# A change to a kernel

A Trainium2 kernel in raw Bass. Each change is traced through the code before it is run; then its result is given, and at the end why.

## The inputs

From the reference program:

~~~python
D_MODEL = 1024
BATCH = 1
SEQ = 512
DEPTH = 2
GRID_W = 64
CTX_LEN = 256
N_EVEN = (DEPTH + 1) // 2
N_ODD = DEPTH // 2
MLA_HEADS = 8
MLA_Q_RANK = 384
MLA_KV_RANK = 256
MLA_NOPE = 64
MLA_ROPE = 32
MLA_V = 64
MLA_QK = MLA_NOPE + MLA_ROPE
GQA_HEADS = 8
GQA_KV_HEADS = 2
GQA_DIM = 64
EVEN_SPLITS = (MLA_Q_RANK, MLA_KV_RANK, MLA_ROPE, GQA_HEADS * GQA_DIM,
               GQA_KV_HEADS * GQA_DIM, GQA_KV_HEADS * GQA_DIM)
EVEN_IN = sum(EVEN_SPLITS)
EVEN_MIX = MLA_HEADS * MLA_V + GQA_HEADS * GQA_DIM
MLSTM_HEADS = 8
MLSTM_QK = 64
MLSTM_V = 128
MLSTM_CONV = 3
MLSTM_CHUNK = 64
ODD_SPLITS = (2 * MLSTM_HEADS * MLSTM_QK, MLSTM_HEADS * MLSTM_V, MLSTM_HEADS * MLSTM_V, 4 * MLSTM_HEADS)
ODD_IN = sum(ODD_SPLITS)
D_FF = 2816
FFN_CONV = 3
Q_BLOCK = 128
ROPE_THETA = 10000.0
EPS = 1e-6
HEAD_DIM = 64
ATTN_HEADS = 8
KV_HEADS = 2
Q_PER_KV = ATTN_HEADS // KV_HEADS
ATTN_WIDTH = ATTN_HEADS * HEAD_DIM
KV_WIDTH = KV_HEADS * HEAD_DIM
WINDOW = 128
BLOCK = 128
def setup_inputs(seed=0):
    out = dict(first_inputs(seed))
    for name, value in second_inputs(seed + 1).items():
        if name != "x":
            out[name + "_2"] = value
    return out
def setup_inputs(seed=0):
    import zlib
    import numpy as np
    out = dict(_drawn_inputs(seed))
    spreads = {}
    factors = {'norm1_g': 4.199,
     'norm2_g': 2.668,
     'ffn_conv_b': 8.0,
     'mla_qa_g': 8.0,
     'mla_w_qb': 2.957,
     'mla_kva_g': 8.0,
     'mla_q_g': 8.0,
     'mla_k_g': 8.0,
     'gqa_q_g': 8.0,
     'gqa_k_g': 8.0,
     'ml_conv_b': 40.434,
     'ml_out_g': 6.998,
     'b_mod_2': 3.332,
     'g_post_2': 8.046,
     'sink_2': 24.367,
     'conv_b_2': 8.0}
    for name, (base, spread) in spreads.items():
        noise = np.random.default_rng([zlib.crc32(name.encode()), seed]).standard_normal(out[name].shape)
        drawn = base * np.exp(spread * noise) if base else spread * noise
        out[name] = __import__('jax').numpy.asarray(drawn.astype(out[name].dtype))
    for name, factor in factors.items():
        out[name] = (out[name] * factor).astype(out[name].dtype)
    return out
~~~

## The kernel

This version passes the check below. Parts that the changes do not touch are left out, as marked.

~~~python
from contextlib import ExitStack
import numpy as np
import concourse.bass as bass
from concourse import mybir
F32 = mybir.dt.float32
F32R = mybir.dt.float32r
ALU = mybir.AluOpType
AF = mybir.ActivationFunctionType
AX = mybir.AxisListType.X
P = 128
D = 1024
KD = D // P
CTX, LAT = 256, 512
TOK = CTX + LAT
HEADS = 8
FF = 2816
FT = FF // P
GROUPS = [(0, 6), (6, 12), (12, 18), (18, 22)]
# ... lines 19 to 24 left out
PARAMS = {}
_n = 0
for _name, _w in (
# ... lines 28 to 30 left out
    ("out_g", HEADS), ("pre_g", 2 * KD), ("post_g", 2 * KD), ("sink", 2 * HEADS),
    ("sc_w", 2 * 3 * 2), ("sc_b", 2 * 2), ("sel", 2),
):
# ... lines 34 to 39 stand in the diff
        self.m = sum(c[1] for c in cols)
        self.t0 = more.pop("t0", 0)
        self.more = more
        self.n = None
        self.sq = None
        self.pair = None
def stream(jobs):
    return ("jobs", jobs)
# ... lines 48 to 53 stand in the diff
        out.append(j)
        if i % every == every - 1:
            out += extra[:per]
            extra = extra[per:]
    return out + extra
def ffn_jobs(layer, t0):
    out = []
    for g, (a, b) in enumerate(GROUPS):
        for i in range(a, b):
            out.append(Job("gate", "ffn_w_up", layer, KD, [(i * P, P)], t0=t0, i=i, g=g, at=i - a))
            out.append(Job("val", "ffn_w_up", layer, KD, [(FF + i * P, P)], t0=t0, i=i, g=g, at=i - a))
        for m in range(KD):
            out.append(Job("addx", "ffn_w_down", layer, b - a, [(m * P, P)], row=a * P, t0=t0, col=m,
                           blk=layer, gate=40, rhs="hid", step=("down", layer, g, m)))
    return out
def plan():
    ph = []
# ... lines 71 to 73 left out
    even = [Job("krope", "att_w_in", 0, KD, [(None, 64), (640, 32)])]
# ... lines 75 to 79 left out
    even = [Job("qk", "att_w_in", 0, KD, [(base + j * 64, 64), (base + (j + 4) * 64, 64)], dst="GQ", at=j,
# ... lines 81 to 85 left out
    even = [Job("qk", "mla_w_qb", 0, 3, [(h * 96, 96)], dst="MQ", at=h, g="mq_g", norm="ONES", dim=96,
# ... lines 87 to 90 left out
    ph.append(stream(mixed(even, ada_jobs("ada_w", 0, 0, 28, 48), 1)))
    ph.append(("attn", "even"))
    rows = [(0, 512)] + [(512 + h * 64, 64) for j in range(4) for h in (j, j + 4)]
# ... lines 94 to 100 stand in the diff
               which=r) for r in range(2)]
    odd += [Job("mlqk", "ml_w_in", 0, KD, [(i * P, P)], i=i, t0=CTX if i < 4 else 0) for i in range(8)]
    odd += [Job("tokmaj", "ml_w_in", 0, KD, [(D + i * P, P)], dst="MV", at=i, width=D, rhs="h") for i in range(8)]
    odd += [Job("osig", "ml_w_in", 0, KD, [(2 * D + i * P, P)], i=i, t0=CTX) for i in range(8)]
    ph.append(stream(odd))
    ph.append(("mlstm",))
    ph.append(stream([Job("addx", "ml_w_out", 0, KD, [(m * P, P)], col=m, blk=1, gate=16, rhs="hl", t0=CTX,
# ... lines 108 to 114 stand in the diff
        s = [Job("qk", "w_in_2", l, KD, [(j * 64, 64), ((j + 4) * 64, 64)], dst="SQT", at=j, scale=0.125, rope="G",
                 t0=t0) for j in range(4)]
        s += [Job("qk", "w_in_2", l, KD, [(512, P)], dst="SK", at=0, scale=1.0, rope="G")]
# ... lines 118 to 133 left out
    return ph
def summed(j):
    return j.kind == "kh" or (j.kind == "qk" and "norm" in j.more)
# ... lines 137 to 156 stand in the diff
            emit(1, mains[-2])
        if len(mains) >= 3:
            emit(2, mains[-3])
    if group:
        emit(1, group)
    for j in mains[-2:]:
# ... lines 163 to 191 stand in the diff
    return [(0, 0, LAT)] if t0 else [(0, CTX, TOK), (1, 0, CTX)]
def segs(t0):
    return [(0, 0, LAT)] if t0 else [(1, 0, CTX), (0, CTX, TOK)]
class Steps:
    def __init__(self):
        self.at, self.known, self.sems = {}, False, {}
# ... lines 198 to 200 left out
class Engine:
    def __init__(self, eng, name, steps):
        self.eng, self.name, self.steps = eng, name, steps
        self.count = 0
        self.seen = {}
    def wait_ge(self, sem, value):
        if value > self.seen.get(id(sem), 0):
            self.eng.wait_ge(sem, value)
            self.seen[id(sem)] = value
    def own(self):
        return self.steps.sems[self.name], self.count
    def mark(self, *key):
        self.count += 1
        self.also(*key)
        return self.steps.sems[self.name], 1
    def also(self, *key):
        if key:
            self.steps.at[key] = (self.name, self.count)
def build_program(nc, dram, step):
    phases, jobs = numbered()
# ... lines 221 to 223 left out
    def sb(name, shape, off, dt=F32):
        return nc.alloc_sbuf_tensor_at(name, shape, dt, offset=base + int(off * kb))
# ... lines 226 to 236 left out
    CONST = sb("CONST", [P, 7, P], 199)
    IDENT, ONES, BLK64, ROTG, ROTM, GE, LE = (CONST[:, i, :] for i in range(7))
    PAR = sb("PAR", [P, NPARAM], 202.5)
    MOD = sb("MOD", [P, 288], 202.5 + (NPARAM * 4 + 31) // 32 / 32)
# ... lines 241 to 243 left out
    CVF = sb("CVF", [P, 2, KD, 2], rest + 0.3125)
# ... lines 245 to 248 left out
    SINKR = sb("SINKR", [P, 4, 2 * HEADS + 2], rest + 1.6875, F32R)
    SINKF = sb("SINKF", [P, 4, 2 * HEADS + 2], rest + 1.6875 + 0.28125)
# ... lines 251 to 256 stand in the diff
    GQ = sb("GQ", [P, 4, TOK], 155)
    GK = sb("GK", [P, 1, TOK], 167)
    VG = sb("VG", [P, 6, P], 170)
    MQ = sb("MQ", [96, HEADS, TOK], 24)
# ... lines 261 to 275 left out
    MV = sb("MV", [P, 6, HEADS, P + 1], 124)
# ... lines 277 to 293 left out
    FTT = sb("FTT", [P, 2, TOK], 116)
# ... lines 295 to 300 left out
    pairs = [ctx.enter_context(nc.psum_tensor(f"pair{i}", [P, D], F32)) for i in range(3)]
    side = [ctx.enter_context(nc.psum_tensor(f"side{i}", [P, LAT], F32)) for i in range(2)]
    def sem(name):
        return ctx.enter_context(nc.semaphore(name))
    step.sems = {n: sem(n) for n in ("pe_done", "act_done", "dve_done", "pool_done")}
    w_loaded = [sem(f"w_loaded{i}") for i in range(NRING)]
    consts_loaded = sem("consts_loaded")
# ... lines 308 to 319 stand in the diff
    def par2(name, p=P):
        return PAR[0:p, PARAMS[name]:PARAMS[name] + 2]
    def vrow(j):
        return T[j.alt] if j.layer == 0 and j.src in ("att_w_in", "mla_w_kvb") else T[2 + j.alt]
    def modcol(blk):
        return [0, 96, 192, 240][blk]
# ... lines 326 to 330 left out
    def attn_pairs(which):
        pairs_of = []
        def pair(**kw):
            kw["b"], kw["r"] = len(pairs_of) // 2, len(pairs_of) % 2
            kw["nt"] = kw["L"] // P
            kw["wide"] = kw["L"] + (kw["sink"] is not None)
            pairs_of.append(kw)
        if which == "even":
            for hp in range(HEADS // 2):
                for qt in range(6):
                    L = CTX if qt < 2 else TOK
                    pair(q=[MQ[:, 2 * hp + s, qt * P:qt * P + P] for s in range(2)], L=L, mask=None, sink=None, split=False,
                         k=[(0, L, [MK[:, 2 * hp + s, 0:L] for s in range(2)])], out=(hp, qt),
                         v=[[VM[:, i, (2 * hp + s) * 64:(2 * hp + s) * 64 + 64] for i in range(L // P)] for s in range(2)])
            for qt in range(6):
                L = CTX if qt < 2 else TOK
                for j in range(4):
                    pair(q=[GQ[64 * s:64 * s + 64, j, qt * P:qt * P + P] for s in range(2)], L=L, mask=None, sink=None, split=True,
                         k=[(0, L, [GK[64 * s:64 * s + 64, 0, 0:L] for s in range(2)])], out=(j, qt),
                         v=[[VG[:, i, 64 * s:64 * s + 64] for i in range(L // P)] for s in range(2)])
        else:
            l = int(which[3])
            t0 = 0 if l == 0 else CTX
            for qt in range(t0 // P, 6):
                beside = [i for i in (qt - 1, qt + 1) if 2 <= i < 6] if qt >= 2 else []
                own = [qt] if qt >= 2 else []
                tiles = beside + [0, 1] + own
                n = len(beside) * P
                ks, mask = [], None
                if own:
                    first = [1 if i < qt else 2 for i in beside]
                    mask = BAND[:, first[0]:first[-1] + 1, :]
                    ks.append((0, n, [SK[64 * s:64 * s + 64, 0, beside[0] * P:beside[-1] * P + P].rearrange("p (t x) -> p t x", x=P)[:, 0::2, :] for s in range(2)]))
                ks.append((n, CTX, [SK[64 * s:64 * s + 64, 0, 0:CTX] for s in range(2)]))
                if own:
                    ks.append((n + CTX, P, [SK[64 * s:64 * s + 64, 0, qt * P:qt * P + P] for s in range(2)]))
                for j in range(4):
                    c = l * HEADS + j
                    sinks = [SINKR[:, 3, c + 4 * s:c + 4 * s + 2] for s in range(2)]
                    pair(q=[SQT[64 * s:64 * s + 64, j, qt * P - t0:qt * P - t0 + P] for s in range(2)], k=ks, L=len(tiles) * P,
                         mask=mask, sink=sinks, split=True, out=(j, qt),
                         v=[[SV[:, i, 64 * s:64 * s + 64] for i in tiles] for s in range(2)])
        return pairs_of
# ... lines 374 to 386 left out
        nc.scalar.activation(dst, src, AF.Ln, bias=EPSC[0:n, :], scale=1.0 / dim).then_inc(*act.mark(*(key + ("ln",))))
        act.wait_ge(*act.own())
        nc.scalar.activation(dst, dst, AF.Exp, scale=-0.5).then_inc(*act.mark(*(key)))
# ... lines 390 to 550 left out
        free[0] = free[1] = [("mixed", n), ("weighed", n - 1, 1)]
        free[2] = [("decay", n, d) for d in range(2)]
# ... lines 553 to 607 left out
    def gate_rows_dve(dve, V, part):
        TT, STT, TS = V.tensor_tensor, V.scalar_tensor_tensor, V.tensor_scalar
# ... lines 610 to 663 left out
    def mlstm_dve(dve, V):
        TT, STT, TS = V.tensor_tensor, V.scalar_tensor_tensor, V.tensor_scalar
# ... lines 666 to 678 left out
        def chain(i):
            dve.wait_ge(*step("rbread"))
            for n in range(3):
                for d in range(2):
                    j = state_from(d)[n]
                    to = j + 1 if d == 0 else j - 1
# ... lines 685 to 730 left out
        def scale(h):
# ... lines 732 to 737 left out
        def gate(h):
            dve.wait_ge(*step("mt", h))
            STT(OS[:, h, :], side[1][:, :], par("out_g", h), OS[:, h, :], ALU.mult, ALU.mult).then_inc(*dve.mark("hmul", h))
        def low(h):
            dve.wait_ge(*step("hhi", h))
            dve.wait_ge(*step("mt", h))
            TT(LL[:, h, :], OS[:, h, :], LH[:, h, :].bitcast(F32), ALU.subtract).then_inc(*dve.mark("hmix", h))
# ... lines 745 to 758 left out
    def _(eng):
        pe = Engine(eng, "pe_done", step)
        free = {}
        uses = [0]
        mm = nc.tensor.matmul
        state = {"hready": [], "first": False, "columns": False, "low": False}
        def take(bank):
# ... lines 766 to 777 stand in the diff
                    strip = side[1][32 * k:32 * k + 32, half * 2 * P:half * 2 * P + 2 * P]
                    ins = mm(strip, CVP[:, round * 4 + k, :], RAW[:, s, k * j.m:(k + 1) * j.m],
                             start=round == 0, stop=round == 1, tile_position=(0, 32 * k))
# ... lines 781 to 790 left out
            src = j.more.get("rhs", "h")
# ... lines 792 to 800 left out
            for c, e in tokens or [(c, min(n, c + 512)) for c in range(0, n, 512)]:
                for k in range(j.k):
                    pe_wait_rhs(j, src, k + lo, j.t0 + c, j.t0 + e)
# ... lines 804 to 821 left out
        def sums(sq, ones, n, rows, key, wait):
# ... lines 823 to 827 left out
            ins.then_inc(*pe.mark(*key))
        def sums_of(s, first, last, key):
            mm(sum_psum(s), ONES, first, start=True, stop=False)
            mm(sum_psum(s), ONES, last, start=False, stop=True).then_inc(*pe.mark(*key))
# ... lines 832 to 843 left out
        for p in phases:
            if p[0] == "cvec":
                pe.wait_ge(consts_loaded, 16 * 4)
            elif p[0] == "jobs":
# ... lines 848 to 854 stand in the diff
                    if stage == 0 and normed and j is held[0]:
                        job(j, [(512, TOK), (CTX, 512)], last=False)
                    elif stage == 0 and normed and j is held[1]:
# ... lines 858 to 860 left out
                    elif stage == 0:
# ... lines 862 to 865 left out
                        if state["low"]:
# ... lines 867 to 870 left out
                            low_sums("ckv", [(0, side[0][:, :]), (LAT, side[1][:, 0:CTX])])
                            free[2] = [("lrstd", "cq", "ln")]
                            free["side0"] = free["side1"] = [("lrstd", "ckv", "ln")]
# ... lines 874 to 879 stand in the diff
                            pe.wait_ge(*step("arow", *key))
                            for f in range(4):
                                ins = mm(pairs[2][:, 2 * f:2 * f + 2], AR[key[0] > 0][:, f * P:f * P + P], par2("sel"), start=True, stop=True)
                            ins.then_inc(*pe.mark("acol", *key))
# ... lines 884 to 923 left out
            elif p[0] == "attn":
# ... lines 925 to 933 left out
                def scores(p):
# ... lines 935 to 941 left out
                    last = [None, None]
# ... lines 943 to 989 left out
                def pv(b, half):
# ... lines 991 to 1020 left out
            elif p[0] == "fourier":
# ... lines 1022 to 1036 left out
                for f in range(2):
# ... lines 1038 to 1043 left out
                    def half(cs, at, n, tiles, table, first):
# ... lines 1045 to 1077 left out
    @block.scalar
    def _(eng):
        act = Engine(eng, "act_done", step)
# ... lines 1081 to 1089 stand in the diff
            act.wait_ge(w_loaded[j.n % NRING], 16 * (j.n // NRING + 1))
            c = j.k * j.m
            act.wait_ge(*act.own())
            nc.scalar.copy(WH[:, j.n % NRING, 0:c], RAW[:, j.n % NRING, 0:c]).then_inc(*act.mark("hi", j.n))
        def epilogue(j, pr):
# ... lines 1095 to 1108 stand in the diff
                A(ring_of[m["dst"]][:, m["at"], 0:n], ps, AF.Identity).then_inc(*act.mark("psum_read", j.n))
            elif j.kind == "silu":
                act.wait_ge(*step("mm", j.n))
                act.wait_ge(*act.own())
                A(ring_of[m["dst"]][:, m["at"], 0:n], ps, AF.Silu).then_inc(*act.mark("psum_read", j.n))
            elif j.kind == "krope":
# ... lines 1115 to 1118 left out
                A(KR[0:96, :], pairs[pr][0:96, 0:TOK], AF.Copy, scale=1.0).then_inc(*act.mark("psum_read", j.n))
            elif j.kind == "tokmaj":
# ... lines 1121 to 1123 left out
                A(vrow(j), pairs[pr][:, 0:TOK], AF.Copy, scale=1.0).then_inc(*act.mark("vrow", j.n))
# ... lines 1125 to 1127 left out
            elif j.kind == "qk":
                act.wait_ge(*step("mm", j.n))
                if "norm" in m:
# ... lines 1131 to 1133 left out
                    A(T[j.alt][0:j.m, :], pairs[pr][0:j.m, 0:TOK], AF.Square).then_inc(*act.mark("sq", j.n))
# ... lines 1135 to 1204 left out
        def square(q, k, col=None):
# ... lines 1206 to 1213 left out
            for s, a, b in lat_first(q["t0"]):
                if col and not (s and col.t0):
                    act.wait_ge(*step("xcol", col.n, s))
                A(T[1][:, a:b], X[:, k, q["t0"] + a:q["t0"] + b], AF.Square).then_inc(*act.mark("nsq", q["id"], s, k))
# ... lines 1218 to 1230 left out
        uses = [0]
        for pi, p in enumerate(phases):
# ... lines 1233 to 1235 left out
            if p[0] == "cvec":
                act.wait_ge(*act.own())
                A(CVF[:].rearrange("p b k s -> p (b k s)"), PAR[:, 0:4 * KD], AF.Silu).then_inc(*act.mark("csilu"))
                act.wait_ge(*step("eps"))
                nc.scalar.preload_act_table_set(LN_EXP)
                for _ in range(AHEAD):
                    split()
# ... lines 1243 to 1252 stand in the diff
                            if j.src == "ffn_w_down" and k == 0:
                                act.wait_ge(*step("hidr", j.layer, FT - 1))
# ... lines 1255 to 1268 left out
            elif p[0] == "norm":
                q = p[1]
                t0, n = q["t0"], TOK - q["t0"]
                late = q["id"] == "s1"
                def root(s, a, b):
                    act.wait_ge(*step("nss", q["id"], s))
                    ln_exp(act, T[3][:, a:b], sum_psum(s), D, ("nrstd", q["id"], s))
                if not late:
                    act.wait_ge(*step("xready", q["id"]))
# ... lines 1278 to 1395 left out
            elif p[0] == "reload":
                act.wait_ge(*step("xctx_free"))
                act.wait_ge(*step("nmul", "b1", 1, KD - 1))
                act.eng.dma_start(X[:, :, 0:CTX], dram["ctx2"]).then_inc(ctx_reloaded, 16)
    @block.vector
    def _(eng):
        dve = Engine(eng, "dve_done", step)
        V = nc.vector
        TT, STT, TS = V.tensor_tensor, V.scalar_tensor_tensor, V.tensor_scalar
# ... lines 1405 to 1413 stand in the diff
            dve.wait_ge(*step("hi", j.n))
            c = j.k * j.m
            dve.wait_ge(*dve.own())
            TT(WL[:, j.n % NRING, 0:c], RAW[:, j.n % NRING, 0:c], WH[:, j.n % NRING, 0:c].bitcast(F32), ALU.subtract).then_inc(*dve.mark("lo", j.n))
        def place_c(b):
            dve.wait_ge(*dve.own())
            V.memset(CVP[:], 0.0).then_inc(*dve.mark())
            dve.wait_ge(*step("csilu"))
            dve.wait_ge(*dve.own())
            V.tensor_copy(CVP[:, :, 0:2], CVF[:, b]).then_inc(*dve.mark("cvec", b))
        def sink_parts():
            c = PARAMS["sink"]
            left = PAR[:, c:c + 2 * HEADS]
            for n in range(2):
                V.tensor_copy(SINKR[:, n, 0:2 * HEADS], left).then_inc(*dve.mark())
                dve.wait_ge(*dve.own())
                TT(SINKF[:, n, 0:2 * HEADS], left, SINKR[:, n, 0:2 * HEADS].bitcast(F32), ALU.subtract).then_inc(*dve.mark())
                left = SINKF[:, n, 0:2 * HEADS]
                if n == 0:
                    TS(SINKF[:, 2, 0:2 * HEADS], SINKR[:, 0, 0:2 * HEADS].bitcast(F32), IDENT[:, 0:1], None, ALU.mult).then_inc(*dve.mark())
                dve.wait_ge(*dve.own())
            STT(SINKF[:, 3, 0:2 * HEADS], SINKR[:, 1, 0:2 * HEADS].bitcast(F32), IDENT[:, 1:2], SINKF[:, 2, 0:2 * HEADS], ALU.mult, ALU.add).then_inc(*dve.mark())
            dve.wait_ge(*dve.own())
            V.memset(SINKF[:, 3, 2 * HEADS:2 * HEADS + 2], 0.0).then_inc(*dve.mark())
            STT(SINKR[:, 3, 0:2 * HEADS], SINKF[:, 1, 0:2 * HEADS], IDENT[:, 2:3], SINKF[:, 3, 0:2 * HEADS], ALU.mult, ALU.add).then_inc(*dve.mark())
# ... lines 1439 to 1447 left out
        def epilogue(j, pr):
# ... lines 1449 to 1499 left out
            elif j.kind == "gc":
                dve.wait_ge(*step("psum_read", j.n))
                dve.wait_ge(*dve.own())
                TT(Y[:, m["at"], 0:n], Y[:, m["at"], 0:n], T[m["at"]][:, 0:n], ALU.mult).then_inc(*dve.mark("ydone", j.layer, m["at"]))
            elif j.kind == "yout":
                i = m["col"]
                dve.wait_ge(*step("ysq", j.layer, i))
                if i == 0:
                    V.tensor_copy(T[2][:, 0:n], T[0][:, 0:n]).then_inc(*dve.mark("pacc", j.layer, 0))
                elif i < KD - 1:
                    dve.wait_ge(*dve.own())
                    TT(T[2][:, 0:n], T[2][:, 0:n], T[i % 2][:, 0:n], ALU.add).then_inc(*dve.mark("pacc", j.layer, i))
        def accumulate(q, k):
# ... lines 1513 to 1515 left out
            dve.wait_ge(*step("nsq", q["id"], k))
            if k:
                dve.wait_ge(*dve.own())
                TT(T[2][:, 0:n], T[2][:, 0:n], T[k % 2][:, 0:n], ALU.add).then_inc(*dve.mark("nacc", q["id"], k))
        def add_post(l, k, s, a, b):
            t0 = 0 if l == 0 else CTX
            x = X[:, k, t0 + a:t0 + b]
            STT(YB[:, k, a:b], YB[:, k, a:b], PAB[:, s, k:k + 1], T[3][:, a:b], ALU.mult, ALU.mult).then_inc(*dve.mark())
            dve.wait_ge(*dve.own())
# ... lines 1525 to 1530 stand in the diff
                b = PARAMS["ada_b"] + blk * 48 if blk < 2 else PARAMS["mod_b"] + (blk - 2) * 24
                dve.wait_ge(*step("acol", blk, g))
                for s in range(2):
                    dve.wait_ge(*dve.own())
                    TT(MOD[:, c + s:c + 8:2], pairs[2][:, s:8:2], PAR[:, b + 4 * g:b + 4 * g + 4], ALU.add).then_inc(*dve.mark())
# ... lines 1536 to 1538 left out
            if j.kind == "tokmaj":
                dve.wait_ge(*step("vturn", j.n))
                dve.wait_ge(*dve.own())
                to = MV[:, :, m["at"], 0:P] if m["dst"] == "MV" else ring_of[m["dst"]][:, :, m["at"] * P:m["at"] * P + P]
                V.tensor_copy(to, pairs[2][:, 0:TOK].rearrange("p (t n) -> p t n", n=P)).then_inc(*dve.mark("vdone", j.n))
# ... lines 1544 to 1559 left out
        def rope_stage(j):
# ... lines 1561 to 1569 left out
            TT(x, x, cos[0:rows, :], ALU.mult).then_inc(*dve.mark())
            t = (RT_MQ if j.more.get("dst") == "MQ" else T[4][:, 0:LAT] if j.src == "w_in_2" else RT_GQ)[0:rows, :]
            dve.wait_ge(*dve.own())
            TT(t, side[0][0:rows, :], sin[0:rows, :], ALU.mult).then_inc(*dve.mark("rotread", j.n))
            dve.wait_ge(*dve.own())
            TT(x, x, t, ALU.add).then_inc(*dve.mark("roped", j.n))
        dve.wait_ge(consts_loaded, 16 * 4)
        for pi, p in enumerate(phases):
# ... lines 1578 to 1580 left out
            if p[0] == "cvec":
# ... lines 1582 to 1588 left out
                    TS(par(name), par(name), float(dim ** -0.5), None, ALU.mult).then_inc(*dve.mark())
                sink_parts()
                dve.also("xready", "a1")
# ... lines 1592 to 1598 stand in the diff
                        if summed(j) or j.kind == "tokmaj":
                            side_jobs = [x for x in js[:i] if x.alt == j.alt and (summed(x) or x.kind == "tokmaj")]
                            last = side_jobs[-1] if side_jobs else None
# ... lines 1602 to 1604 left out
                            last = side_jobs[-1] if side_jobs else None
# ... lines 1606 to 1668 left out
            elif p[0] == "attn":
# ... lines 1670 to 1699 left out
                def scale(p, s):
# ... lines 1701 to 1707 left out
                def out(b):
                    x = prs[2 * b]
                    j, qt = x["out"]
                    got = attn_out().rearrange("p (r t) -> p r t", t=P)
                    if w != "even":
# ... lines 1713 to 1715 left out
                        TT(OSG[:, j:j + 2, cols], got, GA[:, j:j + 2, cols], ALU.mult).then_inc(*dve.mark("oread", w, b))
                    elif x["split"]:
                        cols = slice(qt * P, qt * P + P)
                        dve.wait_ge(*step("ohi", w, b))
                        TT(HL[:, 4 + j:6 + j, cols], got, HH[:, 4 + j:6 + j, cols].bitcast(F32), ALU.subtract).then_inc(*dve.mark("oread", w, b))
# ... lines 1721 to 1737 left out
                if w == "even":
                    for k in range(4, KD):
                        dve.also("attended", k)
                else:
# ... lines 1742 to 1748 stand in the diff
                n = TOK - t0
                uses[0] += 6 if l == 0 else 4
                for f in range(2):
                    pr = uses[0] % 2
                    uses[0] += 1
                    for s, at, size in ((0, 0, LAT), (1, LAT, CTX))[0:2 - l]:
                        h, c = size // 2, pairs[pr][:, at:at + size // 2 + 1]
                        to = FTT[:, f, CTX - t0:size + CTX - t0] if s == 0 else FTT[:, f, 0:CTX]
                        dve.wait_ge(*step("fsin", l, f, s))
                        TT(to[:, 1:h], c[:, 1:h], fsin(f, s), ALU.add).then_inc(*dve.mark())
                        TT(to[:, size - 1:h:-1], c[:, 1:h], fsin(f, s), ALU.subtract).then_inc(*dve.mark())
                        V.tensor_copy(to[:, 0:h + 1:h], c[:, 0:h + 1:h]).then_inc(*dve.mark())
                    dve.also("fdftread", l, f)
                for f in range(2):
# ... lines 1763 to 1766 left out
                    TT(UF[:, f, 0:n], pairs[pr][:, 0:n], SGF[:, f, 0:n], ALU.mult).then_inc(*dve.mark("fwread", l, f))
            elif p[0] == "merge":
# ... lines 1769 to 1771 left out
                for i, src in enumerate((Y[:, 0, :], Y[:, 1, :], UF[:, 0, :], UF[:, 1, :])):
                    dve.wait_ge(*step("mhi", l, i))
                    TT(HL[:, 4 + i, t0:TOK], src[:, 0:n], HH[:, 4 + i, t0:TOK].bitcast(F32), ALU.subtract).then_inc(*dve.mark("merged", l, 4 + i))
# ... lines 1775 to 1790 left out
    def _(eng):
        pool = Engine(eng, "pool_done", step)
        for p in phases:
            if p[0] == "norm":
                q = p[1]
                t0 = q["t0"]
                for s, a, b in lat_first(t0):
                    for k in POOL_LO:
                        t = (T[0], T[1], T[4], T[5])[k % 4]
                        pool.wait_ge(*step("nhi", q["id"], s, k))
                        nc.gpsimd.tensor_tensor(HL[:, k, t0 + a:t0 + b], t[:, a:b], HH[:, k, t0 + a:t0 + b].bitcast(F32), ALU.subtract).then_inc(*pool.mark("hlo", q["id"], s, k))
            elif p[0] == "attn":
                w = p[1]
                prs = attn_pairs(w)
                if w == "even":
                    last = max(i for i, x in enumerate(prs) if not x["split"])
                    pool.wait_ge(*step("s", w, last, 1))
                    pool.wait_ge(*step("oread", w, prs[last]["b"]))
# ... lines 1809 to 1812 left out
                else:
# ... lines 1814 to 1817 left out
                    pool.wait_ge(*step("pv", w, len(prs) // 2 - 1))
                    for k in range(4):
                        nc.gpsimd.tensor_copy(HH[:, k, t0:TOK], OSG[:, k, 0:n]).then_inc(*pool.mark())
                        pool.wait_ge(*pool.own())
# ... lines 1822 to 1827 stand in the diff
                        pool.wait_ge(*pool.own())
                        nc.gpsimd.tensor_copy(DH[:, at, 0:n], T[2 + i % 2][:, 0:n]).then_inc(*pool.mark())
                        pool.wait_ge(*pool.own())
                        nc.gpsimd.tensor_tensor(DL[:, at, 0:n], T[2 + i % 2][:, 0:n], DH[:, at, 0:n].bitcast(F32), ALU.subtract).then_inc(*pool.mark("hidr", j.layer, i))
                        pool.also("hid", j.layer, j.more["g"], at)
    @block.sync
    def _(eng):
        sp = Engine(eng, "sp", step)
# ... lines 1836 to 1845 stand in the diff
                eng.dma_start(X[:], dram["x"]).then_inc(consts_loaded, 16)
        for k in range(KD):
            sp.wait_ge(*step("xfin", 1, 0, k))
            eng.dma_start(dram["out"][k * P:(k + 1) * P, :], X[:, k, CTX:TOK]).then_inc(stored, 16)
        eng.wait_ge(stored, 16 * KD)
    ctx.close()
    step.known = True
def rope_rows(dim, n_freq):
    inv = np.float32(10000.0) ** (-np.arange(n_freq, dtype=np.float32) / np.float32(n_freq))
    t = np.arange(LAT)
    row, col = (t // 64).astype(np.float32), (t % 64).astype(np.float32)
# ... lines 1857 to 1861 left out
        for half in range(2):
# ... lines 1863 to 1896 left out
def lay_out(x):
# ... lines 1898 to 1907 left out
    for name, src in (("norm1", "norm1_g"), ("norm2", "norm2_g"), ("ada_b", "ada_b"), ("mod_b", "b_mod_2"),
                      ("ffn_w", "ffn_conv_w"), ("ffn_b", "ffn_conv_b"), ("qa_g", "mla_qa_g"), ("kva_g", "mla_kva_g"),
                      ("ml_w", "ml_conv_w"), ("ml_b", "ml_conv_b"), ("out_g", "ml_out_g"), ("pre_g", "g_pre_2"),
                      ("post_g", "g_post_2"), ("sc_w", "conv_w_2"), ("sc_b", "conv_b_2")):
# ... lines 1912 to 1926 left out
    jobs = numbered()[1]
# ... lines 1928 to 1951 left out
def tensors(nc, arrays):
    dram = {n: nc.dram_tensor(f"in_{n}", a.shape, F32, kind="ExternalInput").ap() for n, a in arrays.items()}
    dram["out"] = nc.dram_tensor("out_x", (D, LAT), F32, kind="ExternalOutput").ap()
# ... lines 1955 to 1959 left out
    step = Steps()
# ... lines 1961 to 1965 left out
~~~

## The check

Each version is built for the chip and then run in the instruction-level simulator with its race detector on. The run must end, and the outputs must be finite and agree with the reference within bounds. A version can fail by a data race, a semaphore race, a deadlock, NaN or inf, wrong values, a read of memory that it has not written, or a refusal by the build. The simulator fills memory that was never written with NaN and refuses most reads of bytes that still belong to an earlier tile.

## Change 1, to the kernel above

~~~diff
--- before.py
+++ after.py
@@ -34,6 +34,7 @@
     PARAMS[_name] = _n
     _n += _w
 NPARAM = _n
+NO_PRODUCT = ("ada", "mod", "modsum")
 class Job:
     def __init__(self, kind, src, layer, k, cols, row=0, **more):
         self.kind, self.src, self.layer, self.k, self.cols, self.row = kind, src, layer, k, cols, row
@@ -48,6 +49,25 @@
 def ada_jobs(src, layer, blk, a, b):
     return [Job("ada", src, layer, 4, [((2 * c + q // 2) * 2 * P, 2 * P)], row=q % 2 * 4 * P, blk=blk, group=c, q=q)
             for c in range(a // 4, b // 4) for q in range(4)]
+def mod_jobs(src, layer, blk, groups):
+    return [Job("mod", src, layer, 2, [(c * 4 * P, 4 * P)], row=q * 2 * P, blk=blk, group=c, q=q)
+            for c in range(groups) for q in range(4)]
+def with_mods(main, extra):
+    out, extra, due = [], list(extra), []
+    for i, j in enumerate(main):
+        out.append(j)
+        for d in due:
+            d[0] -= 1
+        if due and due[0][0] == 0:
+            out.append(due.pop(0)[1])
+        room = j.kind == "addx" or (j.kind == "val" and j.more["at"] + 1 < GROUPS[j.more["g"]][1] - GROUPS[j.more["g"]][0])
+        if room and extra:
+            b = extra.pop(0)
+            out.append(b)
+            if b.more["q"] == 3:
+                due.append([3, Job("modsum", b.src, b.layer, 0, [], blk=b.more["blk"], group=b.more["group"])])
+    assert not extra
+    return out + [d[1] for d in due]
 def mixed(main, extra, per=1, every=1):
     out, extra = [], list(extra)
     for i, j in enumerate(main):
@@ -94,7 +114,7 @@
     ph.append(stream([Job("addx", "att_w_out", 0, KD, [(m * P, P)], rows=rows, col=m, blk=0, gate=16, rhs="h",
                           step=("attout", m)) for m in range(KD)]))
     ph.append(("norm", dict(id="a2", t0=0, g="norm2", gl=0, blk=0, shift=24, scale=32)))
-    ph.append(stream(mixed(ffn_jobs(0, 0), ada_jobs("ada_w", 1, 1, 0, 48), 2, 2)))
+    ph.append(stream(with_mods(ffn_jobs(0, 0), mod_jobs("ada_w", 1, 1, 12))))
     ph.append(("norm", dict(id="b1", t0=0, g="norm1", gl=1, blk=1, shift=0, scale=8)))
     odd = [Job("gates", "ml_w_in", 0, KD, [c for d in range(2) for s in range(2)
                                            for c in [(3072 + 16 * d + 8 * r + s + 2 * i, 1) for i in range(4)] + [(None, 28)]],
@@ -108,7 +128,7 @@
                           step=("mlout", m)) for m in range(KD)]))
     ph.append(("norm", dict(id="b2", t0=CTX, g="norm2", gl=1, blk=1, shift=24, scale=32)))
     ph.append(("reload",))
-    ph.append(stream(mixed(ffn_jobs(1, CTX), ada_jobs("w_mod_2", 0, 2, 0, 24) + ada_jobs("w_mod_2", 1, 3, 0, 24), 2, 2)))
+    ph.append(stream(with_mods(ffn_jobs(1, CTX), mod_jobs("w_mod_2", 0, 2, 6) + mod_jobs("w_mod_2", 1, 3, 6))))
     for l in range(2):
         t0 = 0 if l == 0 else CTX
         ph.append(("norm", dict(id=f"s{l}", t0=0, g="pre_g", gl=l, blk=2 + l, shift=0, scale=8)))
@@ -137,20 +157,22 @@
 def staged(js):
     out, mains, seen, group = [], [], set(), None
     def emit(stage, j):
-        if (stage, j.n) not in seen:
-            seen.add((stage, j.n))
+        if (stage, j) not in seen:
+            seen.add((stage, j))
             out.append((stage, j))
     for j in js:
-        if j.kind != "ada" and mains and summed(mains[-1]):
+        if j.kind not in NO_PRODUCT and mains and summed(mains[-1]):
             if len(mains) >= 2:
                 emit(2, mains[-2])
             emit(1, mains[-1])
         emit(0, j)
+        if j.kind == "mod":
+            continue
         if group:
             emit(1, group)
             group = None
-        if j.kind == "ada":
-            group = j if j.more["q"] == 3 else None
+        if j.kind in ("ada", "modsum"):
+            group = j if j.kind == "modsum" or j.more["q"] == 3 else None
             continue
         mains.append(j)
         if len(mains) >= 2:
@@ -163,29 +185,37 @@
         emit(1, j)
     for j in mains[-2:]:
         emit(2, j)
-    late = []
+    late, products = [], [j for j in js if j.kind not in ("mod", "modsum")]
     for stage, j in out:
         late.append((stage, j))
         if stage == 0:
-            i = js.index(j)
-            late += [(3 + d, js[i - 1 - d]) for d in range(2) if i > d and js[i - 1 - d].sq]
-    return late + [(3 + d, js[-1 - e]) for e, d in ((0, 0), (1, 1), (0, 1)) if js[-1 - e].sq]
+            if j.kind in ("mod", "modsum"):
+                continue
+            i = products.index(j)
+            late += [(3 + d, products[i - 1 - d]) for d in range(2) if i > d and products[i - 1 - d].sq]
+    return late + [(3 + d, products[-1 - e]) for e, d in ((0, 0), (1, 1), (0, 1)) if products[-1 - e].sq]
 def numbered():
     ph = plan()
     for a, p in zip(ph, ph[1:]):
         if p[0] == "norm" and a[0] == "jobs":
-            last = a[1][3:3 + KD] if p[1]["id"] == "a1" else a[1][-KD:]
+            last = a[1][3:3 + KD] if p[1]["id"] == "a1" else [j for j in a[1] if j.kind not in NO_PRODUCT][-KD:]
             for k, j in enumerate(last):
                 j.sq = (p[1], k)
-    n = alt = 0
+    n = alt = mods = 0
     for p in ph:
         if p[0] == "jobs":
             for j in p[1]:
+                if j.kind == "modsum":
+                    continue
+                if j.kind == "mod":
+                    j.b = mods
+                    mods += 1
+                    continue
                 j.n = n
                 n += 1
                 j.alt = alt % 2
                 alt += j.kind != "ada"
-    return ph, [j for p in ph if p[0] == "jobs" for j in p[1]]
+    return ph, [j for p in ph if p[0] == "jobs" for j in p[1] if j.kind != "modsum"]
 def conv_halves(t0):
     return [(0, LAT)] if t0 else [(0, CTX), (CTX, TOK)]
 def lat_first(t0):
@@ -251,6 +281,8 @@
     assert base + (rest + 1.6875 + 0.5625) * kb <= 229376, rest
     PAB = STAT[:, 0:16].rearrange("p (s k) -> p s k", s=2)
     AR = [sb(f"AR{i}", [P, 4 * P], (137, 150)[i])[:, :] for i in range(2)]
+    ACC = sb("ACC", [P, 2, 2, LAT], 140)
+    MODW = sb("MODW", [P, 4, 2, LAT], 152)
     CQ = sb("CQ", [P, 3, TOK], 140)
     CKV = sb("CKV", [P, 2, TOK], 149)
     VM = sb("VM", [P, 6, 512], 140)
@@ -308,12 +340,14 @@
     ctx_reloaded = sem("ctx_reloaded")
     dft_loaded = sem("dft_loaded")
     stored = sem("stored")
+    mod_loaded = [sem(f"mod_loaded{i}") for i in range(4)]
     block = ctx.enter_context(nc.Block())
-    offs = []
+    offs = {}
     o = 0
     for j in jobs:
-        offs.append(o)
+        offs[j] = o
         o += P * j.k * j.m
+    ringed = [j for j in jobs if j.kind != "mod"]
     def par(name, i=0, p=P):
         c = PARAMS[name] + i
         return PAR[0:p, c:c + 1]
@@ -766,12 +800,26 @@
             for key in free.pop(bank, []):
                 pe.wait_ge(*step(*key))
         def job(j, tokens=None, last=True):
+            if j.kind == "mod":
+                return
+            if j.kind == "modsum":
+                key = j.more["blk"], j.more["group"]
+                take("side1")
+                pe.wait_ge(*step("macc", *key))
+                for v in range(2):
+                    for half in range(2):
+                        k = 2 * v + half
+                        ins = mm(side[1][32 * k:32 * k + 32, 0:2 * P], ONES[:, 0:32], ACC[:, key[1] % 2, v, half * 2 * P:half * 2 * P + 2 * P],
+                                 start=True, stop=True, tile_position=(0, 32 * k))
+                ins.then_inc(*pe.mark("strips", *key))
+                free["side1"] = [("arow",) + key]
+                return
             s = j.n % NRING
             wh, wl = ([t[:, s, k * j.m:(k + 1) * j.m] for k in range(j.k)] for t in (WH, WL))
             if j.kind == "ada":
                 half, round = j.more["q"] // 2, j.more["q"] % 2
                 if j.more["q"] == 0:
-                    pe.wait_ge(*step("cvec", 0 if j.src == "ada_w" else 1))
+                    pe.wait_ge(*step("cvec", 0))
                     take("side1")
                 pe.wait_ge(w_loaded[s], 16 * (j.n // NRING + 1))
                 for k in range(j.k):
@@ -848,7 +896,7 @@
                 js = p[1]
                 for j in js:
                     j.pair = None
-                held = [j for j in js if j.kind != "ada"][0:2]
+                held = [j for j in js if j.kind not in NO_PRODUCT][0:2]
                 normed = state["first"] and not any(j.t0 for j in held)
                 state["first"] = False
                 for stage, j in staged(js):
@@ -874,6 +922,14 @@
                         if j.kind == "osig" and j.more["i"] in (2, 3):
                             gate_columns_pe(pe, take, free, j.more["i"] - 2)
                     if stage == 1:
+                        if j.kind == "modsum":
+                            key = j.more["blk"], j.more["group"]
+                            take(2)
+                            pe.wait_ge(*step("arow", *key))
+                            for t in range(2):
+                                ins = nc.tensor.transpose(pairs[2][:, t * P:t * P + P], AR[1][:, t * P:t * P + P], IDENT)
+                            ins.then_inc(*pe.mark("acol", *key))
+                            free[2] = [("mod", key[0], 4 * key[1])]
                         if j.kind == "ada":
                             key = j.more["blk"], j.more["group"]
                             take(2)
@@ -1081,9 +1137,9 @@
         A = nc.scalar.activation
         nsplit = [0]
         def split():
-            if nsplit[0] == len(jobs):
+            if nsplit[0] == len(ringed):
                 return
-            j = jobs[nsplit[0]]
+            j = ringed[nsplit[0]]
             nsplit[0] += 1
             if j.kind == "ada":
                 return
@@ -1095,14 +1151,20 @@
             n = TOK - j.t0
             ps = pairs[pr][:, 0:n]
             m = j.more
-            if j.kind == "ada":
+            if j.kind == "modsum":
+                key = m["blk"], m["group"]
+                act.wait_ge(*step("strips", *key))
+                act.wait_ge(*step("acol", *((key[0], key[1] - 1) if key[1] else (key[0] - 1, (12, 12, 6)[key[0] - 1] - 1))))
+                act.wait_ge(*act.own())
+                A(AR[1][:, 0:2 * P], side[1][:, 0:2 * P], AF.Copy, scale=1.0).then_inc(*act.mark("arow", *key))
+            elif j.kind == "ada":
                 key = m["blk"], m["group"]
                 if m["q"] == 3:
                     act.wait_ge(*step("mm", j.n))
-                    if key[1] or key[0]:
-                        act.wait_ge(*step("acol", *((key[0], key[1] - 1) if key[1] else (key[0] - 1, (12, 12, 6)[key[0] - 1] - 1))))
+                    if key[1]:
+                        act.wait_ge(*step("acol", key[0], key[1] - 1))
                     act.wait_ge(*act.own())
-                    A(AR[key[0] > 0], side[1][:, :], AF.Copy, scale=1.0).then_inc(*act.mark("arow", *key))
+                    A(AR[0], side[1][:, :], AF.Copy, scale=1.0).then_inc(*act.mark("arow", *key))
             elif j.kind == "keep":
                 act.wait_ge(*step("mm", j.n))
                 act.wait_ge(*act.own())
@@ -1243,10 +1305,11 @@
             elif p[0] == "jobs":
                 js = p[1]
                 for stage, j in staged(js):
-                    if stage == 0:
-                        split()
+                    if stage == 0 and j.kind != "mod":
+                        if j.kind != "modsum":
+                            split()
                         epilogue(j, uses[0] % 2)
-                        uses[0] += j.kind != "ada"
+                        uses[0] += j.kind not in NO_PRODUCT
                     if stage == 3:
                         q, k = j.sq
                         if j.kind == "addx":
@@ -1405,9 +1468,9 @@
         nsplit = [0]
         uses = [0]
         def split():
-            if nsplit[0] == len(jobs):
+            if nsplit[0] == len(ringed):
                 return
-            j = jobs[nsplit[0]]
+            j = ringed[nsplit[0]]
             nsplit[0] += 1
             if j.kind == "ada":
                 return
@@ -1525,6 +1588,18 @@
             TT(x, x, YB[:, k, a:b], ALU.add).then_inc(*dve.mark("xfin", l, s, k))
         def scale_stage(j):
             m = j.more
+            if j.kind == "modsum":
+                blk, g = m["blk"], m["group"]
+                c = modcol(blk) + 8 * g
+                b = (PARAMS["ada_b"] + 48 if blk == 1 else PARAMS["mod_b"] + (blk - 2) * 24) + 4 * g
+                dve.wait_ge(*step("acol", blk, g))
+                for t in range(2):
+                    got = pairs[2][:, t * P:t * P + P].rearrange("p (s h x) -> p h s x", s=2, h=2)[:, :, :, 0]
+                    to = MOD[:, c:c + 8].rearrange("p (h t s) -> p h t s", h=2, t=2)[:, :, t, :]
+                    TT(to, got, PAR[:, b + t:b + t + 3:2].unsqueeze(2).to_broadcast([P, 2, 2]), ALU.add).then_inc(*dve.mark())
+                for i in range(4):
+                    dve.also("mod", blk, 4 * g + i)
+                return
             if j.kind == "ada":
                 blk, g = m["blk"], m["group"]
                 c = modcol(blk) + 8 * g
@@ -1592,7 +1667,7 @@
             elif p[0] == "jobs":
                 js = p[1]
                 for stage, j in staged(js):
-                    if stage == 0:
+                    if stage == 0 and j.kind not in ("mod", "modsum"):
                         i = js.index(j)
                         split()
                         j.pair_dve = uses[0] % 2
@@ -1742,7 +1817,6 @@
                     dve.also("gated", int(w[3]))
             elif p[0] == "mlstm":
                 mlstm_dve(dve, V)
-                place_c(1)
             elif p[0] == "fourier":
                 l = p[1]
                 t0 = 0 if l == 0 else CTX
@@ -1822,6 +1896,32 @@
                         nc.gpsimd.tensor_tensor(HL[:, k, t0:TOK], OSG[:, k, 0:n], HH[:, k, t0:TOK].bitcast(F32), ALU.subtract).then_inc(*pool.mark("merged", l, k))
             elif p[0] == "jobs":
                 for j in p[1]:
+                    if j.kind == "mod":
+                        blk, g, q = j.more["blk"], j.more["group"], j.more["q"]
+                        acc = ACC[:, g % 2]
+                        if (blk, g, q) == (1, 0, 0):
+                            pool.wait_ge(*step("csilu"))
+                            pool.wait_ge(*step("pv", "even", len(attn_pairs("even")) // 2 - 1))
+                        if (blk, g, q) == (2, 0, 0):
+                            pool.wait_ge(*step("mt", HEADS - 1))
+                        if q == 0 and g >= 2:
+                            pool.wait_ge(*step("strips", blk, g - 2))
+                        if q == 0 and g < 2 and blk == 3:
+                            pool.wait_ge(*step("strips", 2, 4 + g))
+                        pool.wait_ge(mod_loaded[j.b % 4], 16 * (j.b // 4 + 1))
+                        for k in range(2):
+                            if (q, k) != (0, 0):
+                                pool.wait_ge(*pool.own())
+                            for v in range(2):
+                                w, c = MODW[:, j.b % 4, k, :], CVF[:, blk > 1, 2 * q + k, v:v + 1]
+                                if (q, k) == (0, 0):
+                                    ins = nc.gpsimd.tensor_scalar(acc[:, v, :], w, c, None, ALU.mult)
+                                else:
+                                    ins = nc.gpsimd.scalar_tensor_tensor(acc[:, v, :], w, c, acc[:, v, :], ALU.mult, ALU.add)
+                                ins.then_inc(*pool.mark())
+                        pool.also("modread", j.b)
+                        if q == 3:
+                            pool.also("macc", blk, g)
                     if j.kind == "val":
                         i, n, at = j.more["i"], TOK - j.t0, j.more["at"]
                         pool.wait_ge(*step("val", j.layer, i))
@@ -1836,10 +1936,21 @@
         eng.dma_start(PAR[:], dram["params"]).then_inc(consts_loaded, 16)
         eng.dma_start(CONST[:], dram["consts"]).then_inc(consts_loaded, 16)
         for j in jobs:
+            c = j.k * j.m
+            src = dram["w"][offs[j]:offs[j] + P * c].rearrange("(p c) -> p c", p=P)
+            if j.kind == "mod":
+                if j.b == 0:
+                    sp.wait_ge(*step("pv", "even", len(attn_pairs("even")) // 2 - 1))
+                if j.b == 48:
+                    sp.wait_ge(*step("hmix", HEADS - 1))
+                    sp.wait_ge(*step("mt", HEADS - 1))
+                    sp.wait_ge(*step("hhi", HEADS - 1))
+                if j.b >= 4:
+                    sp.wait_ge(*step("modread", j.b - 4))
+                eng.dma_start(MODW[:, j.b % 4].rearrange("p k c -> p (k c)"), src).then_inc(mod_loaded[j.b % 4], 16)
+                continue
             if j.n >= NRING:
                 sp.wait_ge(*step("mm", j.n - NRING))
-            c = j.k * j.m
-            src = dram["w"][offs[j.n]:offs[j.n] + P * c].rearrange("(p c) -> p c", p=P)
             eng.dma_start(RAW[:, j.n % NRING, 0:c], src).then_inc(w_loaded[j.n % NRING], 16)
             if j.n == 1:
                 eng.dma_start(TR[:], dram["rope"]).then_inc(consts_loaded, 16)
~~~

### Trace

1. Hunks in order.
   - `NO_PRODUCT`, `mod_jobs`, `with_mods`: new kinds "mod" (k=2, m=512) and "modsum", for blocks 1, 2 and 3.
   - Plan: both FFN streams use `with_mods`.
   - `staged`/`numbered`: keyed by job object; "mod" gets `j.b`, not `j.n`.
   - `ACC` at 140 KiB, `MODW` at 152 KiB; four `mod_loaded` semaphores; `offs` becomes a dict; `ringed`.
   - PE: strip sums into `side[1]`, two transposes into `pairs[2]`.
   - ACT: `AR[1]` copy. DVE: bias add into `MOD`; `place_c(1)` removed.
   - Pool: products. SP: loads into `MODW`.

2. Counts of `with_mods`. Groups hold 6, 6, 6 and 4 tiles. Rooms are 5+8, 5+8, 5+8 and 3+8, which is 50. The extras number 12*4 = 48 in the first stream and 24+24 = 48 in the second, so `assert not extra` holds. The 48th lands after addx m=5 of the last group; only m=6 and m=7 follow, so the last modsum is appended by `out + [d[1] for d in due]`. `staged` emits its stage 1 through the final `if group: emit(1, group)`.

3. Does the trailing modsum break the norm bookkeeping? `numbered` filters `NO_PRODUCT` before `[-KD:]`, so the eight addx carry `sq`. `products.index(j)` and `products[-1 - e]` filter out only "mod" and "modsum", which in these streams selects the same jobs. Consistent.

4. Missing attributes: a mod has no `alt`. The printed reader, `x.alt == j.alt` over `js[:i]`, is guarded by `summed(j) or j.kind == "tokmaj"`, and FFN streams hold neither. A second list near lines 1602-1604 is left out. `j.n` stays None for mods; PE returns at once, ACT and DVE skip them, and SP `continue`s before the `j.n` tests.

5. Arithmetic. Pool: `acc[:, v, :]` sums `w * CVF[:, blk > 1, 2*q+k, v]`. The row block is q*256+k*128, so index 2q+k is right. (0,0) uses `tensor_scalar` as the initial write; the other seven accumulate. PE writes strip k=2v+half, columns half*256.., to partitions 32k..32k+31, all equal to the column sum. The transpose gives `pairs[2][x, t*P + 32*(2v+h)]`. The view `(s h x) -> p h s x` at x=0 yields [h, s] for column h*256+t*128+p. The target `(h t s)` is column 4h+2t+s, which is 2*chunk+s with chunk=2h+t. The bias slice takes b+t and b+t+2, matching h. Block 1 offset is +48, blocks 2 and 3 are (blk-2)*24. Values agree with the old layout.

6. PSUM. The four `start=True` strips lie in different 32-partition quadrants of one bank, and the Trainium skill states that a first matmul clears flags per bank and quadrant. ACT reads columns 0:256, exactly the written ones. `take("side1")` waits on the former `arow`; `take(2)` waits on "mod" of the former group.

7. Could the last strips in `side[1]`, now at the stream's end, meet the next norm's sums? The definition of `sum_psum` is left out. In any case ACT issues the last `arow` at the modsum's stage 0, before the stage 3 square of the final addx. Sums of that norm depend on that square, and `act_done` counts both, so a wait on it also covers `arow`.

8. ACC reuse. Index g%2. For g>=2 `strips(blk, g-2)` is awaited; for block 3, g=0 and 1 wait `strips(2, 4)` and `strips(2, 5)`. Block 2, g<2 waits `mt(7)`, later on PE than block 1's strips. Accumulating steps wait `pool.own()`, which orders each of them after the sum it reads. Operands are all SBUF, so Pool's lack of a PSUM port is respected.

9. MODW slots: b%4, 8 KiB total per two buffers, 16 KiB in all. SP waits `modread(b-4)`, Pool waits 16*(b//4+1). At b=4 that is 32 on slot 0, with only one DMA in flight per semaphore. The last, b=95, waits 16*24 = 384 on slot 3. No foreign increments can satisfy it.

10. Overlaps. ACC covers 140..148, AR[1] 150..152, MODW 152..168. In the first stream these cover VM (140..152), CQ, CKV, GQ (155..167) and the first KiB of GK. SP and Pool both wait the last "pv" of 48/2-1 = 23, and PE reads scores and values before that; AR[1] follows through macc and strips. In the second, ACC covers MV (124..148.2), read by PE before `mt(7)`. MODW waits `hmix`, `mt` and `hhi` of head 7; the printed readers of OS are `gate` and `low`, and `hmix` marks the later one. Offsets of OS, LH, LL, DH and DL are left out, so whether ml_w_out still reads something there is not shown.

11. Between streams: does osig or tokmaj overwrite MODW/ACC too soon? Their writers follow PE matmuls issued after `strips(1, 11)`, which waited macc, which follows every modread. Closed.

12. Deadlock? modsum comes three mains after q=3. If q=3 follows val M0, Pool needs val M0, which DVE marks at its stage 0; modsum follows M3. If q=3 follows addx0, that addx already needs Pool's hid. SP blocks at mod b on `modread(b-4)`: in the addx region the mod after addx4 needs Pool past val5. That would stop ACT's split only if AHEAD reached about 5; AHEAD and NRING are left out. SP's mod 0 wait needs attention, whose output weights are earlier in SP order.

13. Removed `place_c(1)`: only block 0 ada jobs remain, and they wait `cvec 0`. Pool reads CVF after "csilu". The split count uses `ringed`, which includes ada, so its index still matches `j.n`. The `acol` fallback for (1,0) is (0,11), for (2,0) is (1,11) and for (3,0) is (2,5), all marked.

14. DVE bias: one PSUM input; the two TTs write disjoint columns; "mod" carries the second's count, which needs both increments. The old per-iteration own wait is not needed for disjoint outputs.

15. Weighing: no printed line yields a fault. The riskiest access is the DMA into MODW over the mLSTM region, closed for OS by the `hmix`/`mt`/`hhi` waits; residual risk is hidden offsets and AHEAD. The forecast is a pass.

Verdict before the run: it passes the check (chance of passing: 75 in 100).

### Result

The version was refused by the build.

~~~text
ValueError: I-18449: Engine Pool is invalid for TensorScalarPtr instruction. Must be DVE. A scalar_tensor_tensor runs only on the Vector engine (DVE), and the compiler refuses the program. Use nc.vector.scalar_tensor_tensor
  line 2074, in kernel: build_program(nc, tensors(nc, arrays), step)
  line 1864, in build_program: @block.gpsimd
  line 1920, in _: ins = nc.gpsimd.scalar_tensor_tensor(acc[:, v, :], w, c, acc[:, v, :], ALU.mult, ALU.add)
~~~

## Trying a fix

The message refuses an instruction on the Pool engine: `scalar_tensor_tensor` lowers to TensorScalarPtr, which must run on DVE. Lines 1864 and 2074 are only the block and its caller. Line 1920 is the fault, the `else` branch that change 1 adds for a "mod" job. For block 1, q=0, k=0 the two `nc.gpsimd.tensor_scalar` calls were built; the next pass, k=1, reaches the refused call. Step 5 checked its arithmetic only. A repair that keeps this work on Pool has to form the product and the sum with separate Pool instructions, and needs room for the product, because both values of `v` read `w`. `AR[1]` columns 256 to 511 serve: the changed copy writes and the transposes read only columns 0 to 255. The last product, for v=1, can overwrite `w`. No other printed Pool line uses the refused call.

~~~diff
--- before.py
+++ after.py
@@ -1913,11 +1913,16 @@
                             if (q, k) != (0, 0):
                                 pool.wait_ge(*pool.own())
-                            for v in range(2):
-                                w, c = MODW[:, j.b % 4, k, :], CVF[:, blk > 1, 2 * q + k, v:v + 1]
-                                if (q, k) == (0, 0):
-                                    ins = nc.gpsimd.tensor_scalar(acc[:, v, :], w, c, None, ALU.mult)
-                                else:
-                                    ins = nc.gpsimd.scalar_tensor_tensor(acc[:, v, :], w, c, acc[:, v, :], ALU.mult, ALU.add)
-                                ins.then_inc(*pool.mark())
+                            w = MODW[:, j.b % 4, k, :]
+                            cs = [CVF[:, int(blk > 1), 2 * q + k, v:v + 1] for v in range(2)]
+                            if (q, k) == (0, 0):
+                                for v in range(2):
+                                    nc.gpsimd.tensor_scalar(acc[:, v, :], w, cs[v], None, ALU.mult).then_inc(*pool.mark())
+                                continue
+                            for v, a, e in ((0, 0, 2 * P), (0, 2 * P, 4 * P), (1, 0, 4 * P)):
+                                part = w if v else AR[1][:, 2 * P:4 * P]
+                                nc.gpsimd.tensor_scalar(part, w[:, a:e], cs[v], None, ALU.mult).then_inc(*pool.mark())
+                                pool.wait_ge(*pool.own())
+                                nc.gpsimd.tensor_tensor(acc[:, v, a:e], part, acc[:, v, a:e], ALU.add).then_inc(*pool.mark())
+                                pool.wait_ge(*pool.own())
                         pool.also("modread", j.b)
                         if q == 3:
~~~

Every Pool call is now a `tensor_scalar`, which the builder had accepted, or a `tensor_tensor`, already used there. Own waits order each product, sum and reuse of the 1 KiB scratch; `modread` and `macc` carry the last sum's count, so the refill follows the in-place product. No space is added. The remaining risks are a later refusal of the pointer scalar on Pool, left-out owners of the reused regions, and a deadlock that depends on AHEAD. A pass is somewhat more likely than not. Chance of passing: 62 in 100.

The patched version passed the check.

The run confirms that the split form builds and passes; the patched version was not run on a chip. The patch cures the fault and keeps the move to Pool; it adds waits, so that each sum waits for its product and each later product waits for the sum before it. The message's rule for TensorScalarPtr does not bar every pointer scalar from Pool: `nc.gpsimd.tensor_scalar` with the pointer `c` builds and passes. The forecast's "Every Pool call" is false: `nc.gpsimd.tensor_copy` remains. The run does not test each added wait alone.

## Why change 1 failed

The deciding rule is the builder's, given by the message: the fused form `scalar_tensor_tensor` belongs to the Vector engine. It is a rule about the instruction, not about buffers, semaphores or order. Before the change the printed Pool compute calls were only `nc.gpsimd.tensor_tensor` and `nc.gpsimd.tensor_copy`, and the printed fused calls went through `V = nc.vector`, so these lines never met the rule.

On a chip. The build refuses this version, so no program exists and nothing reaches a chip.

The trace in hindsight. Step 8 stopped short. It closed the Pool operands with "Operands are all SBUF, so Pool's lack of a PSUM port is respected", which is true. That tests the memory of the operands; whether Pool accepts the instruction was assumed. Step 5 checked the arithmetic of the same loop and passed over the engine.

The printed code gave a reason to stop: the change put a form on Pool that no printed line had put there, while each other printed use of it is `STT`, bound to the Vector engine. The code could raise the question; the answer is the builder's rule in the message.

Step 15's "no printed line yields a fault" falls with it. The other counts, such as 50 rooms, 48 extras and 384 on slot 3, stand. The patched version left the buffer offsets and the cross-engine waits of the change as they were, and passed.

To carry over. When a change moves arithmetic to Pool, check each new instruction's legality on that engine apart from its operands' memory: here `scalar_tensor_tensor` is refused on Pool, while `tensor_scalar` followed by `tensor_tensor` builds.
